# A change to a kernel

A Trainium2 kernel in Tile. Each change is traced through the code before it is run; then its result is given, and at the end why.

## The inputs

From the reference program:

~~~python
D_MODEL = 1024
BATCH = 1
SEQ = 1024
DEPTH = 1
MIX_WIDTH = D_MODEL
MLSTM_WIDTH = MIX_WIDTH // 2
ATTN_WIDTH = MIX_WIDTH - MLSTM_WIDTH
MLSTM_HEADS = 4
MLSTM_HEAD_DIM = MLSTM_WIDTH // MLSTM_HEADS
MLSTM_QKV_BLOCK = 4
MLSTM_CONV = 5
MLSTM_CHUNK = 64
ATTN_HEAD_DIM = 64
ATTN_HEADS = ATTN_WIDTH // ATTN_HEAD_DIM
DILATED_PATTERNS = ((128, 1), (512, 4), (2048, 16))
ATTN_BLOCK = 64
REL_BUCKETS = 32
REL_MAX_DIST = 1024
N_EXPERTS = 16
EC_CAPACITY_FACTOR = 2
D_FF_EXPERT = 2 * D_MODEL
NORM_EPS = 1e-6
N_MOD = 6
PROJ_WIDTHS = (MLSTM_WIDTH, MLSTM_WIDTH, MLSTM_HEADS, MLSTM_HEADS, MLSTM_HEADS, MLSTM_HEADS,
               ATTN_WIDTH, ATTN_WIDTH, ATTN_WIDTH)
PROJ_TOTAL = sum(PROJ_WIDTHS)
kernel_name = "hybrid_mlstm_dilated_attn_ec_moe"
~~~

The reference program's inputs, by name, type and shape:

~~~text
x: float32 [1, 1024, 1024]
c: float32 [1, 1024]
w_ada: float32 [1, 1024, 6144]
b_ada: float32 [1, 6144]
norm1_g: float32 [1, 1024]
w_in: float32 [1, 1024, 2576]
conv_w: float32 [1, 5, 512]
conv_b: float32 [1, 512]
w_q_blk: float32 [1, 128, 4, 4]
w_k_blk: float32 [1, 128, 4, 4]
w_v_blk: float32 [1, 128, 4, 4]
b_igate: float32 [1, 2, 4]
b_fgate: float32 [1, 2, 4]
mlstm_norm_g: float32 [1, 512]
mlstm_skip: float32 [1, 512]
q_norm_g: float32 [1, 64]
k_norm_g: float32 [1, 64]
rel_bias: float32 [32, 8]
w_out: float32 [1, 1024, 1024]
norm2_g: float32 [1, 1024]
w_router: float32 [1, 1024, 16]
b_router: float32 [1, 16]
w_gate: float32 [1, 16, 1024, 2048]
w_up: float32 [1, 16, 1024, 2048]
w_down: float32 [1, 16, 2048, 1024]
~~~

## The kernel

This version passes the check below. Parts that the changes do not touch are left out, as marked.

~~~python
import math
from contextlib import ExitStack
import numpy as np
import concourse.bass as bass
import concourse.tile as tile
from concourse import mybir
from concourse.masks import make_identity
F32 = mybir.dt.float32
F32R = mybir.dt.float32r
BF16 = mybir.dt.bfloat16
I32 = mybir.dt.int32
AF = mybir.ActivationFunctionType
OP = mybir.AluOpType
AX = mybir.AxisListType
PSUM = bass.MemoryType.PSUM
P = 128
S = 1024
D = 1024
NT = S // P
KT = D // P
ML = 512
MH = 4
AH = 8
AE = 64
NE = 16
FF = 2048
PROJ = 2576
EPS = 1e-6
NEG = -1.0e30
RB = 32
REL_MAX = 1024
F1LEN = 384
F2ROW = 128
F2LEN = 7 * F2ROW
TL = F1LEN + F2LEN
OHN = TL + F2ROW
GATE0 = 1024
Q0 = 1040
RING = 10
CUTS = 3
AT = (1, 3, 5, 7)
WHOLE = {"w_gate": 4, "w_up": 4, "w_down": 0}
def _bucket(rel):
    half = RB // 2
    exact = half // 2
    n = np.abs(rel)
    ratio = np.log(np.maximum(n, 1).astype(np.float32) / np.float32(exact)) / np.float32(math.log(REL_MAX / exact))
    large = np.minimum(exact + (ratio.astype(np.float32) * np.float32(half - exact)).astype(np.int32), half - 1)
    return np.where(rel > 0, half, 0) + np.where(n < exact, n, large)
def _onehot(rel, valid):
    oh = np.zeros((RB, rel.size), np.float32)
    oh[_bucket(rel), np.arange(rel.size)] = valid
    return oh
def shape_constants():
# ... lines 55 to 66 left out
    same = ex[:, None] == ex[None, :]
    seg_c = np.stack([same & (seg[:, None] < seg[None, :]), same], axis=1).astype(np.float32)
    return {"c_seg": np.ascontiguousarray(seg_c), "c_oh": np.ascontiguousarray(oh), "c_mask": np.ascontiguousarray(np.broadcast_to(mask, (AH, mask.size)))}
def bc(ap, n, offset=0):
    return bass.AP(tensor=ap.tensor, offset=ap.offset + offset, ap=[[0, n], [1, ap.shape[-1] - offset]])
def interleave(*streams):
    live = [[0.0, n, g, w] for n, (g, w) in enumerate(streams)]
    while live:
        s = min(live, key=lambda x: (x[0], x[1]))
        try:
            s[0] += next(s[2]) * s[3]
        except StopIteration:
            live.remove(s)
class K:
    def __init__(self, ctx, tc, I, out, dbg=None):
        self.ctx, self.tc, self.nc, self.I, self.out, self.dbg = ctx, tc, tc.nc, I, out, dbg or {}
    def pool(self, name, stack, bufs=1, space=None, side=None):
        kw = dict(name=name, bufs=bufs, reuse_waits="tile")
        if space is not None:
            kw["space"] = space
        if side is not None:
            kw["side"] = side
        return stack.enter_context(self.tc.tile_pool(**kw))
    def split(self, hi, lo, src):
        self.nc.scalar.activation(hi, src, AF.Copy)
        self.nc.vector.tensor_sub(lo, src, hi)
    def rsqrt(self, pool, out, ss, n, tag):
        nc = self.nc
        shp = list(ss.shape)
        v = pool.tile(shp, F32, name=tag + "_v")
        y = pool.tile(shp, F32, name=tag + "_y")
        t = pool.tile(shp, F32, name=tag + "_t")
        nc.vector.tensor_scalar(v, ss, 1.0 / n, EPS, op0=OP.mult, op1=OP.add)
        nc.vector.tensor_scalar(y.bitcast(I32), v.bitcast(I32), -0.5, 1597463007.0, op0=OP.mult, op1=OP.add)
        for it in range(3):
            nc.vector.tensor_mul(t, y, y)
            nc.vector.scalar_tensor_tensor(t, t, -0.5, v, op0=OP.mult, op1=OP.mult)
            nc.vector.scalar_tensor_tensor(out if it == 2 else y, t, 1.5, y, op0=OP.add, op1=OP.mult)
    def consts(self):
        nc, I = self.nc, self.I
        cp = self.cp
        self.ident = cp.tile([P, P], F32, name="ident")
        make_identity(nc, self.ident)
        self.ones = cp.tile([P, P], F32, name="ones")
        nc.vector.memset(self.ones, 1.0)
        self.c_sb = cp.tile([P, KT], F32, name="c_sb")
        nc.scalar.dma_start(out=self.c_sb, in_=I["c"].rearrange("o (p k) -> p (o k)", k=KT))
        self.sc = cp.tile([P, KT], F32, name="silu_c")
        self.w4 = self.tmp.tile([P, 3, MH, 4], F32, name="w4")
# ... lines 116 to 119 left out
        self.vcols = cp.tile([P, P], F32, name="vcols")
        self.amat = self.mc.tile([P, MH, P], F32, name="amat")
        self.bdv = self.mc.tile([P, MH, P], F32, name="bdv")
        self.mask = self.mc.tile([P, 2, P], F32, name="mask")
        self.gbias = self.mc.tile([36, 2], F32, name="gbias")
        self.gqk = cp.tile([P, AE], F32, name="gqk")
        self.modc = cp.tile([P, 4 * KT], F32, name="mod_cols")
        rows = self.tmp.tile([P, P], F32, name="vrows")
        nc.vector.memset(rows, 0.0)
        at = 0
# ... lines 130 to 135 left out
    def consts2(self):
        nc = self.nc
        ps = self.psA.tile([P, 512], F32, name="pa")
        nc.tensor.transpose(ps[:, :P], self.vrows, self.ident)
        nc.vector.tensor_copy(self.vcols, ps[:, :P])
    def vcol(self, name, i, n=1):
        a = self.vec_rows[name] + i
        return self.vcols[:, a:a + n]
    def phase_start(self):
        nc, I = self.nc, self.I
        self.hp = self.pool("hT", self.st_proj, side="right")
        self.hTh = self.hp.tile([P, KT, S], F32R, name="hTh")
        self.hTl = self.hp.tile([P, KT, S], F32R, name="hTl")
        self.wp = self.pool("w_in", self.st_proj, side="right")
        wada = I["w_ada"].rearrange("(p k) (j n) -> p k j n", k=KT, j=6)
        with ExitStack() as st:
            xp = self.pool("x_in", st)
            ss = xp.tile([P, NT], F32, name="ss1")
            rs = xp.tile([P, NT], F32, name="rs1")
            xT = xp.tile([P, KT, S], F32, name="xT")
            aws, his, los = [], [], []
            def ada_load(k):
                aw = xp.tile([P, KT, 2, P], F32, name="ada_w", bufs=2)
                for j in range(2):
                    nc.sync.dma_start(out=aw[:, :, j, :], in_=wada[:, :, j, P * k:P * (k + 1)])
                aws.append(aw)
            xs = [xp.tile([P, D], F32, name="x", bufs=NT) for _ in range(NT)]
# ... lines 163 to 173 left out
            for g in range(2):
# ... lines 175 to 177 left out
                for k in range(KT):
                    ps = self.psB.tile([P, 4, P], F32, name="pb")
# ... lines 180 to 185 left out
            def ada_acc(k):
                pcs.append(None)
                if k < 2:
                    accs.append(None)
                    pcs[k] = self.psB.tile([P, 512], F32, name="pb")
# ... lines 191 to 193 left out
                else:
                    accs.append(xp.tile([P, 2, P], F32, name="ada_acc", bufs=2))
# ... lines 196 to 199 left out
            for k in range(KT):
# ... lines 201 to 207 left out
                if pc is None:
                    pc = self.psB.tile([P, 512], F32, name="pb")
                    for j in range(2):
                        nc.tensor.matmul(pc[:, j:j + 1], accs[k][:, j, :], self.ones[:, 0:1], start=True, stop=True)
                mod = xp.tile([P, 2], F32, name="mod", bufs=2)
# ... lines 213 to 225 left out
        pss.append([self.psB.tile([P, 512], F32, name="pb") for _ in range(2)])
# ... lines 227 to 229 left out
        self.og = [self.yp.tile([P, S], F32, name="og", bufs=MH + 1) for h in range(MH)]
        self.mp = self.pool("mlstm_in", self.st_mp)
        self.xm = [self.mp.tile([P, S + 4], F32, name=f"xm{h}") for h in range(MH)]
        self.gcol = self.mp.tile([P, 3, NT, 2 * MH], F32, name="gcol")
# ... lines 234 to 245 left out
        if "hTh" in self.dbg:
            nc.sync.dma_start(out=self.dbg["hTh"], in_=self.hTh.bitcast(F32))
    def ada_sum(self, acc, aw, k0=0):
        nc = self.nc
        for j in range(aw.shape[1]):
            k = k0 + j
            if k == 0:
                nc.vector.tensor_scalar(acc, aw[:, j], self.sc[:, k:k + 1], None, op0=OP.mult)
            else:
                nc.vector.scalar_tensor_tensor(acc, aw[:, j], self.sc[:, k:k + 1], acc, op0=OP.mult, op1=OP.add)
    def xps(self, t):
        if t < 2:
            return self.psA.tile([P, 512], F32, name="pa")
        return self.psB.tile([P, 512], F32, name="pb")
    def mm3_stat(self, ps, wh, wl, k):
        nc = self.nc
        for b in range(2):
            nc.tensor.matmul(ps[b], wh, self.hTh[:, k, b * 512:(b + 1) * 512], start=(k == 0), stop=False)
        for b in range(2):
            nc.tensor.matmul(ps[b], wh, self.hTl[:, k, b * 512:(b + 1) * 512], start=False, stop=False)
        for b in range(2):
            nc.tensor.matmul(ps[b], wl, self.hTh[:, k, b * 512:(b + 1) * 512], start=False, stop=(k == KT - 1))
    def w_pair(self, c0, n, q):
        nc = self.nc
        wv = self.I["w_in"].rearrange("(k p) n -> p k n", p=P)
        raw = self.wp.tile([P, 2, 512], F32, name="wraw", bufs=2)
        nc.sync.dma_start(out=raw[:, :, :n], in_=wv[:, 2 * q:2 * q + 2, c0:c0 + n])
        h = self.wp.tile([P, 2, 512], F32R, name="wh", bufs=4)
        l = self.wp.tile([P, 2, 512], F32R, name="wl", bufs=4)
        self.split(h[:, :, :n], l[:, :, :n], raw[:, :, :n])
        return [h[:, 0, :], h[:, 1, :]], [l[:, 0, :], l[:, 1, :]]
    def w_chunk(self, c0, n):
        hi, lo = [], []
        for q in range(KT // 2):
            h, l = self.w_pair(c0, n, q)
            hi += h
            lo += l
        return hi, lo
    def gates_proj(self):
        nc, wp = self.nc, self.wp
        wv = self.I["w_in"].rearrange("(k p) n -> p k n", p=P)
        with ExitStack() as st:
            gp = self.pool("w_gates", st, side="right")
            raw = gp.tile([P, KT, 16], F32, name="wg_raw")
            nc.scalar.dma_start(out=raw, in_=wv[:, :, GATE0:GATE0 + 16])
            pad = gp.tile([P, KT, P], F32, name="wg_pad")
# ... lines 292 to 294 left out
            h = gp.tile([P, KT, P], F32R, name="wg_h")
            l = gp.tile([P, KT, P], F32R, name="wg_l")
            self.split(h, l, pad)
            ps = [self.psA.tile([P, 512], F32, name="pa") for _ in range(2)]
# ... lines 299 to 301 left out
    def proj_stream(self):
        nc = self.nc
        hTh, hTl = self.hTh, self.hTl
        for c in range(3):
            hi, lo = self.w_chunk(Q0 + ML * c, ML)
            for i in range(NT):
                ps = self.psA.tile([P, 512], F32, name="pa")
# ... lines 309 to 315 left out
                ev = self.wp.tile([P, ML], F32, name="ev")
# ... lines 317 to 325 left out
    def gate_stream(self):
        nc = self.nc
        hi, lo = self.w_chunk(512, 512)
        for t in range(MH):
            ps = [self.psA.tile([P, 512], F32, name="pa") for _ in range(2)]
            for k in range(KT):
                self.mm3_stat(ps, hi[k][:, t * P:(t + 1) * P], lo[k][:, t * P:(t + 1) * P], k)
                if k % 2:
                    yield 2.6
            for b in range(2):
                s = self.wp.tile([P, 512], F32, name="ev")
                nc.scalar.activation(s, ps[b], AF.Sigmoid)
                y = self.og[t][:, b * 512:(b + 1) * 512]
                nc.vector.tensor_mul(y, y, s)
            if "ym" in self.dbg:
                nc.sync.dma_start(out=self.dbg["ym"][t * P:(t + 1) * P, :], in_=self.og[t])
    def mlstm_consts(self):
        nc, I = self.nc, self.I
# ... lines 344 to 353 left out
        bm = tp.tile([P, 32, 4], F32, name="bmask")
# ... lines 355 to 359 left out
        for h in range(MH):
            bts = []
            for q in range(3):
                dst = self.bdv[:, h, :] if q == 2 else tp.tile([P, P], F32, name="bd", bufs=2)
                nc.vector.tensor_mul(dst.rearrange("p (g j) -> p g j", j=4), bm,
                                     self.w4[:, q, h, :][:, None, :].to_broadcast([P, 32, 4]))
                if q < 2:
                    ps = self.psB.tile([P, 512], F32, name="pb")
                    nc.tensor.transpose(ps[:, :P], dst, self.ident)
                    bt = tp.tile([P, P], F32, name=f"bdT{q}")
                    nc.vector.tensor_copy(bt, ps[:, :P])
                    bts.append(bt)
            ps = self.psB.tile([P, 512], F32, name="pb")
            nc.tensor.matmul(ps[:, :P], bts[0], bts[1], start=True, stop=True)
            nc.scalar.activation(self.amat[:, h, :], ps[:, :P], AF.Copy, scale=1.0 / math.sqrt(P))
    def mlstm_gates(self):
        nc, tc, cw = self.nc, self.tc, self.cw
        R = lambda tag: cw.tile([36, S], F32, name="row_" + tag, tag=tag, bufs=self.tags[tag])
# ... lines 378 to 409 left out
        mp = cw.tile([36, NT], F32, name="mprev")
# ... lines 411 to 417 left out
        for j, x in ((0, r_), (4, wi), (1, c_), (3, ws), (2, em)):
# ... lines 419 to 426 left out
            else:
                ps = self.psB.tile([P, 512], F32, name="pb")
# ... lines 429 to 433 left out
    def mlstm_conv(self, h):
        nc = self.nc
        xm = self.xm[h]
        a = self.cw.tile([P, S], F32, name="xc", bufs=2)
        cw = lambda j: self.vcol("conv_w", 4 * j + h)
        nc.vector.tensor_scalar(a, xm[:, 0:S], cw(0), self.vcol("conv_b", h), op0=OP.mult, op1=OP.add)
        for j in range(1, 5):
            nc.vector.scalar_tensor_tensor(a, xm[:, j:j + S], cw(j), a, op0=OP.mult, op1=OP.add)
        nc.scalar.activation(a, a, AF.Silu)
        return a
    def mlstm_stream(self):
        nc, cw = self.nc, self.cw
        E1 = P + 1
        T = lambda tag, shape=None: cw.tile(shape or [P, S], F32, name="m_" + tag, tag=tag, bufs=self.tags[tag])
# ... lines 448 to 450 left out
        for h in range(MH):
            xc, xm = xcs[h], self.xm[h]
            q = T("q")
            for b in range(2):
                ps = self.psB.tile([P, 512], F32, name="pb")
# ... lines 456 to 461 left out
            for b in range(2):
                ps = self.psB.tile([P, 4, P], F32, name="pb")
# ... lines 464 to 467 left out
                ps = self.psB.tile([P, 4, P], F32, name="pb")
# ... lines 469 to 473 left out
            W, QW_, KW, DEC = [], [], [], []
            for d in range(2):
# ... lines 476 to 483 left out
                dec = cw.tile([P, NT], F32, name="dec", bufs=4)
# ... lines 485 to 491 left out
            for b in range(2):
                ps = self.psB.tile([P, 4, P], F32, name="pb")
# ... lines 494 to 505 left out
            C = [None, None]
            for s in range(NT):
                if s < NT - 1:
                    u = self.psB.tile([P, 512], F32, name="pb")
# ... lines 510 to 513 left out
                n = self.psB.tile([P, 512], F32, name="pb")
# ... lines 515 to 520 left out
                if s < NT - 1:
                    for d in range(2):
                        c = s if d == 0 else NT - 1 - s
                        cn = cw.tile([P, E1], F32, name=f"C{d}", bufs=2)
# ... lines 525 to 529 left out
                den = cw.tile([P, 2], F32, name="den", bufs=4)
# ... lines 531 to 542 left out
            ss = cw.tile([P, NT], F32, name="ss", bufs=2)
            nc.vector.tensor_reduce(ss, sq, axis=AX.X, op=OP.add)
            rs = cw.tile([P, NT], F32, name="rs", bufs=2)
# ... lines 546 to 548 left out
            for b in range(2):
                ps = self.psB.tile([P, 4, P], F32, name="pb")
# ... lines 551 to 555 left out
    def attn_tables(self):
        nc, I, tc = self.nc, self.I, self.tc
        self.tab_d = tc.dram_tile([AH, TL], F32, name="tab_d")
        tp = self.tmp
        rb = tp.tile([RB, AH], F32, name="rb")
        nc.scalar.dma_start(out=rb, in_=I["rel_bias"])
        mk = tp.tile([AH, OHN], F32, name="mk")
        nc.scalar.dma_start(out=mk, in_=I["c_mask"])
        gq = tp.tile([P, 2, AE], F32, name="gq", tag="bd", bufs=2)
        for j, n in enumerate(("q_norm_g", "k_norm_g")):
            nc.scalar.dma_start(out=gq[:, j], in_=bc(I[n].rearrange("(o e) -> o e", o=1), P))
        for c0 in range(0, OHN, 512):
            n = min(512, OHN - c0)
            oh = tp.tile([RB, 512], F32, name="oh")
            nc.scalar.dma_start(out=oh[:, :n], in_=I["c_oh"][:, c0:c0 + n])
            yield
            ps = self.psB.tile([P, 512], F32, name="pb")
# ... lines 573 to 576 left out
        m = tp.tile([AH, F2ROW], F32, name="tm")
        nc.vector.tensor_max(m, a4, a16)
        e = tp.tile([AH, 2, F2ROW], F32, name="te")
# ... lines 580 to 584 left out
        nc.vector.tensor_add(a4, e[:, 0], m)
        nc.scalar.dma_start(out=self.tab_d, in_=mk[:, :TL])
        nc.vector.scalar_tensor_tensor(self.gqk, gq[:, 0], 1.0 / math.sqrt(AE), gq[:, 1], op0=OP.mult, op1=OP.mult)
    def attn_pair_load(self, hp):
        nc = self.nc
        cols = slice(P * hp, P * (hp + 1))
        qk = self.aa.tile([P, 2, NT, P], F32, name="qk", bufs=2)
        for j in range(2):
            nc.sync.dma_start(out=qk[:, j], in_=self.qkv_d[j, :, cols].rearrange("(i p) n -> p i n", p=P))
        vd = self.qkv_d[2][:, cols]
        vn = self.aa.tile([P, NT + 1, P], F32, name="vn", bufs=2)
        nc.sync.dma_start(out=vn[0:64, 0, :], in_=vd[0:64, :])
        nc.sync.dma_start(out=vn[:, 1:NT, :], in_=vd[64:S - 64, :].rearrange("(j p) n -> p j n", p=P))
        nc.sync.dma_start(out=vn[0:64, NT, :], in_=vd[S - 64:S, :])
        vs = self.aa.tile([P, 4, 2, P], F32, name="vs", bufs=2)
        for u in range(2):
            for bl in range(2):
                nc.sync.dma_start(out=vs[64 * bl:64 * bl + 64, :, u, :],
                                  in_=vd.rearrange("(a b c) n -> b a c n", b=4, c=4)[2 * u + bl])
        tb = self.tab_d
        tabs = []
        for h in (2 * hp, 2 * hp + 1):
            raw = self.aa.tile([P, 3, 256], F32, name="t_raw", tag="qk_sq")
            nc.sync.dma_start(out=raw[:, 0], in_=bass.AP(tensor=tb.tensor, offset=tb.offset + h * TL + 1, ap=[[1, P], [1, 256]]))
            for u in range(2):
                for bl in range(2):
                    o = tb.offset + h * TL + F1LEN + (3 - 2 * bl - u) * F2ROW + 1
                    nc.sync.dma_start(out=raw[bl::2, 1 + u], in_=bass.AP(tensor=tb.tensor, offset=o, ap=[[1, 64], [F2ROW, 4], [1, 64]]))
            t1 = self.aa.tile([P, 256], F32, name="t1", bufs=4)
            t2 = self.aa.tile([P, 2, 4, 64], F32, name="t2", bufs=4)
            nc.scalar.activation(t1, raw[:, 0, ::-1], AF.Copy)
            nc.scalar.activation(t2.rearrange("p u b a -> p (u b) a"), raw[:, 1:3].rearrange("p u (b a) -> p (u b) a", a=64)[:, :, ::-1], AF.Copy)
            tabs.append((t1, t2))
        self.pairs[hp] = dict(qk=qk, vn=vn, vs=vs, tabs=tabs)
    def attn_pair_norm(self, hp):
        nc = self.nc
        qk = self.pairs[hp]["qk"]
        x = qk.rearrange("p j i (h e) -> p (j i h) e", e=AE)
        n = 2 * NT * 2
        ss = self.aa.tile([P, n], F32, name="qk_ss", bufs=2)
        for j in range(2):
            sq = self.aa.tile([P, NT, P], F32, name="qk_sq")
            nc.scalar.activation(sq, qk[:, j], AF.Square)
            nc.vector.tensor_reduce(ss[:, j * n // 2:(j + 1) * n // 2], sq.rearrange("p i (h e) -> p (i h) e", e=AE), axis=AX.X, op=OP.add)
        rs = self.aa.tile([P, n], F32, name="qk_rs", bufs=2)
        self.rsqrt(self.aa, rs, ss, AE, "qkn")
        for j in (1, 0):
            y = x[:, j * n // 2:(j + 1) * n // 2, :]
            nc.vector.tensor_mul(y, y, rs[:, j * n // 2:(j + 1) * n // 2, None].to_broadcast([P, n // 2, AE]))
        nc.gpsimd.tensor_mul(y, y, self.gqk[:, None, :].to_broadcast([P, n // 2, AE]))
    def attn_pair_T(self, hp):
        nc, aw = self.nc, self.aw
        qk = self.pairs[hp]["qk"]
        T = [(aw.tile([P, S], F32R, name="qT", bufs=4), aw.tile([P, S], F32R, name="kTh", bufs=4),
              aw.tile([AE, S], F32R, name="kTl", bufs=4)) for _ in range(2)]
        self.pairs[hp]["T"] = T
        for b in range(2):
            t = slice(b * 512, (b + 1) * 512)
            for j in (1, 0):
                ps = self.ptp.tile([P, 4, P], F32, name="tp")
                for i in range(4):
                    nc.tensor.transpose(ps[:, i, :], qk[:, j, 4 * b + i, :], self.ident)
                pf = ps.rearrange("p a b -> p (a b)")
                for z in range(2):
                    qT, kh, kl = T[z]
                    x = pf[AE * z:AE * (z + 1)]
                    if j == 0:
                        nc.scalar.activation(qT[:AE, t], x, AF.Copy)
                        nc.vector.tensor_sub(qT[AE:, t], x, qT[:AE, t])
                    else:
                        nc.scalar.activation(kh[:AE, t], x, AF.Copy)
                        nc.scalar.activation(kh[AE:, t], x, AF.Copy)
                        nc.vector.tensor_sub(kl[:, t], x, kh[:AE, t])
                yield 0.9
    def attn_cols(self, order, i):
        if order == 0:
            return (64, 256) if i == 0 else (0, 192) if i == NT - 1 else (0, 256)
        return (0, 256)
    def attn_A(self, u):
        nc, aw, st = self.nc, self.aw, self.st
        h, order, g = u["h"], u["order"], u["g"]
        pr = self.pairs[h // 2]
        qT, kh, kl = pr["T"][h % 2]
        q8 = qT.rearrange("p (n u c) -> p c u n", u=2, c=4)
        t1, t2 = pr["tabs"][h % 2]
        kh4 = kh.rearrange("p (a b c) -> p c b a", b=4, c=4)
        kl4 = kl.rearrange("p (a b c) -> p c b a", b=4, c=4)
        sp = self.psp.tile([P, 2, 256], F32, name="sp")
        u["p"] = pt = [aw.tile([P, 256], F32, name="p", bufs=6) for _ in range(2)]
        for j in range(2):
            i = 2 * g + j
            if order == 0:
                w0 = min(max(P * i - 64, 0), S - 256)
                ql, kwh, kwl = qT[:, i * P:(i + 1) * P], kh[:, w0:w0 + 256], kl[:, w0:w0 + 256]
            else:
                ql, kwh, kwl = q8[:, i // 2, i % 2], kh4[:, i // 2], kl4[:, i // 2]
            nc.tensor.matmul(sp[:, j, :], ql, kwh, start=True, stop=False)
            nc.tensor.matmul(sp[:, j, :], ql[:AE], kwl, start=False, stop=True)
        for j in range(2):
            i = 2 * g + j
            c0, c1 = self.attn_cols(order, i)
            s0 = 64 if order == 0 and i == NT - 1 else 0
            tab = t1 if order == 0 else t2[:, i % 2].rearrange("p b a -> p (b a)")
            nc.vector.tensor_tensor_reduce(pt[j][:, c0:c1], sp[:, j, s0:s0 + c1 - c0], tab[:, c0:c1], -1.0, -NEG, OP.add, OP.min,
                                           st[:, order, 0, i, h:h + 1])
        for j in range(2):
            i = 2 * g + j
            c0, c1 = self.attn_cols(order, i)
            nc.scalar.activation(pt[j][:, c0:c1], pt[j][:, c0:c1], AF.Exp, bias=st[:, order, 0, i, h:h + 1], scale=-1.0, accum_out=st[:, order, 1, i, h:h + 1])
    def attn_B(self, u):
        nc, aw = self.nc, self.aw
        order, g, pt = u["order"], u["g"], u["p"]
        tp = self.ptp.tile([P, 2, 2, P], F32, name="tp")
        u["ts"] = ts = aw.tile([P, 2, 2, P], F32, name="pT", bufs=3)
# ... lines 699 to 706 left out
        A = slice(0, P)
# ... lines 708 to 718 left out
    def attn_C(self, us):
        nc = self.nc
        hp, order, g = us[0]["h"] // 2, us[0]["order"], us[0]["g"]
        pair = self.pairs[hp]
        op = self.pop.tile([P, 512], F32, name="op")
# ... lines 724 to 740 left out
    def attn_merge(self, hp, psum):
# ... lines 742 to 744 left out
        x = mg.tile([P, NT, 2, 2], F32, name="st_out")
# ... lines 746 to 748 left out
        y = mg.tile([P, NT, 2, 2], F32, name="st_in")
        nc.sync.dma_start(out=y, in_=sd.rearrange("(i p) q h -> p i q h", p=P))
        for _ in range(4):
# ... lines 752 to 754 left out
        T = lambda n: mg.tile([P, NT, 2], F32, name=n)
        M, l, l_ = T("mM"), T("ml"), T("ml2")
        e = mg.tile([P, 2, 2, NT], F32, name="me")
# ... lines 758 to 770 left out
        ps = psum()
        nc.tensor.transpose(ps[:32, :P], e.rearrange("p o h i -> p (o h i)"), self.ident)
        w = mg.tile([32, P], F32, name="mw")
# ... lines 774 to 777 left out
        for o in range(2):
            t = self.m1.tile([P, S], F32, name="wb", tag="xin", bufs=2)
# ... lines 780 to 782 left out
        for _ in range(4):
# ... lines 784 to 792 left out
    def phase_attn(self, st):
        self.aw = aw = self.pool("attn_work", st, side="right")
# ... lines 795 to 797 left out
        self.st = self.yap.tile([P, 2, 2, NT, AH], F32, name="stats")
        self.O2 = {}
        psum = lambda: self.ptp.tile([P, 512], F32, name="tp")
        for _ in self.attn_pair_T(0):
            pass
        units = [dict(h=2 * hp + z, order=o, g=g) for hp in range(AH // 2) for o in range(2) for g in range(4) for z in range(2)]
        n = len(units)
        side = []
        for s in range(n + 3):
            if s < n:
                u = units[s]
                if s % 16 == 0:
                    self.O2[s // 16] = self.m1.tile([P, S], F32, name="O2", tag="xTh", bufs=2)
                if s % 16 == 2 and s // 16 < 3:
                    self.attn_pair_norm(s // 16 + 1)
                if s % 16 == 4 and s // 16 < 2:
                    self.attn_pair_load(s // 16 + 2)
                if s % 16 == 8 and s // 16 < 3:
                    side.append(self.attn_pair_T(s // 16 + 1))
                self.attn_A(u)
            if s == 48:
                side.append(self.ada_rows(aw, psum))
            if 0 <= s - 2 < n:
                self.attn_B(units[s - 2])
# ... lines 822 to 833 left out
    def ada_stream(self):
        nc = self.nc
        wada = self.I["w_ada"].rearrange("(p k) n -> p k n", k=KT)
        for q in range(2 * KT):
            c = (KT + q) * 256
            acc = self.cw.tile([P, 256], F32, name="ada_acc2")
            for k in range(0, KT, 2):
                aw = self.cw.tile([P, 2, 256], F32, name="ada_w2", bufs=3)
# ... lines 842 to 845 left out
            ps = self.psB.tile([P, 512], F32, name="pb")
# ... lines 847 to 850 left out
    def ada_rows(self, pool, psum):
        nc, I = self.nc, self.I
        rows = self.rp.tile([P, 3 * D], F32, name="rows")
        self.gate2 = self.m1.tile([P, D], F32, name="gate2")
        g2 = self.aa.tile([P, D], F32, name="g2row", tag="qk_sq")
        nc.scalar.dma_start(out=g2, in_=bc(I["norm2_g"].rearrange("(o n) -> o n", o=1), P))
        for c in range(8):
            t = slice(c * 512, (c + 1) * 512)
            col = pool.tile([P, 4, P], F32, name="col_b")
            nc.gpsimd.tensor_copy(col, self.modc[:, 4 * c:4 * c + 4][:, :, None].to_broadcast([P, 4, P]))
            yield
            ps = psum()
            for j in range(4):
                nc.tensor.matmul(ps[:, j * P:(j + 1) * P], col[:, j], self.ident, start=True, stop=True)
            if c // 2 == 2:
                nc.vector.scalar_tensor_tensor(rows[:, t], ps, 1.0, g2[:, (c % 2) * 512:(c % 2 + 1) * 512], op0=OP.add, op1=OP.mult)
            else:
                dst = self.gate2[:, (c % 2) * 512:(c % 2 + 1) * 512] if c >= 6 else rows[:, t]
                nc.scalar.activation(dst, ps, AF.Copy)
            yield
        self.gate1, self.B2, self.A2 = (rows[:, j * D:(j + 1) * D] for j in range(3))
    def route_consts(self, ps):
        nc, I, rt = self.nc, self.I, self.rt
        self.iota1 = rt.tile([P, P], F32, name="iota1")
        nc.gpsimd.iota(self.iota1, pattern=[[1, P]], base=1, channel_multiplier=0, allow_small_or_imprecise_dtypes=True)
        self.segm = rt.tile([P, 2, P], F32, name="segm")
        nc.scalar.dma_start(out=self.segm, in_=I["c_seg"])
        self.lg = rt.tile([P, NT, NE], F32, name="logits")
        self.aff = rt.tile([P, NT, 32], F32, name="aff")
        nc.gpsimd.memset(self.aff, 0.0)
        self.affT = rt.tile([P, 2, P], F32, name="affT")
        self.R = rt.tile([P, NT, NE, 5], BF16, name="route_rhs")
        col = rt.tile([P, NE], F32, name="iota_p")
# ... lines 884 to 887 left out
        wr = rt.tile([P, KT, NE], F32, name="w_router", tag="r_work", bufs=2)
        nc.scalar.dma_start(out=wr, in_=I["w_router"].rearrange("(k p) e -> p k e", p=P))
        br = rt.tile([P, NE], F32, name="b_router", tag="iota_p")
        nc.scalar.dma_start(out=br, in_=bc(I["b_router"].rearrange("(o n) -> o n", o=1), P))
        ac = rt.tile([P, KT], F32, name="a2_col")
        nc.vector.scalar_tensor_tensor(ac, self.modc[:, 2 * KT:3 * KT], 1.0, self.vcol("norm2_g", 0, KT), op0=OP.add, op1=OP.mult)
        self.wra = rt.tile([P, KT, NE], F32, name="wra")
        nc.vector.tensor_mul(self.wra, wr, ac[:, :, None].to_broadcast([P, KT, NE]))
        for k in range(KT):
            col = rt.tile([P, P], F32, name="col_b2", tag="bit_a", bufs=2)
# ... lines 898 to 900 left out
        self.brow = rt.tile([P, NE], F32, name="brow")
        nc.vector.tensor_add(self.brow, ps[:, :NE], br)
        yield
    def out_tail(self, i, x1, ss):
        nc, m1 = self.nc, self.m1
        s = m1.tile([P, 1], F32, name="s2", bufs=2)
        nc.vector.tensor_add(s, ss[:, 0, i:i + 1], ss[:, 1, i:i + 1])
        rs = m1.tile([P, 1], F32, name="rs2", bufs=NT)
        self.rsqrt(m1, rs, s, D, "n2")
        h2 = m1.tile([P, D], F32, name="h2", tag="xin", bufs=2)
# ... lines 911 to 921 left out
        hT = m1.tile([P, KT, P], F32, name="x1T", tag="xTh", bufs=2)
        for b in range(2):
            ps = self.psm.tile([P, 4, P], F32, name="pm")
# ... lines 925 to 928 left out
        ps = self.psm.tile([P, 512], F32, name="pm")
# ... lines 930 to 933 left out
    def phase_out(self):
        nc, I, tc, m1 = self.nc, self.I, self.tc, self.m1
        psum = lambda: self.psm.tile([P, 512], F32, name="pm")
# ... lines 937 to 939 left out
        ss = m1.tile([P, 2, NT], F32, name="ss2")
        with ExitStack() as st:
            wo = self.pool("w_out", st, side="right")
            W, mh, raw = [], [], []
            def w_load(k):
                raw.append(self.rp.tile([P, D], F32, name="wo_raw", bufs=2))
                nc.sync.dma_start(out=raw[-1], in_=wv[:, k, :])
            def prep(k):
# ... lines 948 to 952 left out
                wh, wl = (wo.tile([P, D], F32R, name=f"wo{n}{k}") for n in "hl")
# ... lines 954 to 957 left out
                h = wo.tile([P, S], F32R, name=f"mix{k}")
                l = (self.yp if k < MH else self.yap).tile([P, S], F32R, name="mix_l", tag="og" if k < MH else "ya", bufs=MH + 1)
                self.split(h, l, src[k])
                mh.append((h, l))
            def mm(ps, i, c, k):
                t, n = slice(i * P, (i + 1) * P), slice(c * 512, (c + 1) * 512)
                wh, wl = W[k]
                h, l = mh[k]
                nc.tensor.matmul(ps, h[:, t], wh[:, n], start=(k == 0), stop=False)
                nc.tensor.matmul(ps, h[:, t], wl[:, n], start=False, stop=False)
                nc.tensor.matmul(ps, l[:, t], wh[:, n], start=False, stop=(k == KT - 1))
            X = {}
            def x_load(i):
                X[i] = wo.tile([P, D], F32, name="xres", bufs=4)
                nc.sync.dma_start(out=X[i], in_=I["x"][i * P:(i + 1) * P, :])
            def epilogue(i, c, ps):
                x, t = X[i][:, c * 512:(c + 1) * 512], slice(c * 512, (c + 1) * 512)
                nc.vector.tensor_add(x, ps, x)
                sq = self.rp.tile([P, 512], BF16, name="sq2", tag="wo_raw", bufs=2)
                nc.scalar.activation(sq, x, AF.Square, accum_out=ss[:, c, i:i + 1])
                nc.sync.dma_start(out=self.out[i * P:(i + 1) * P, t], in_=x)
                if "x1" in self.dbg:
                    nc.sync.dma_start(out=self.dbg["x1"][i * P:(i + 1) * P, t], in_=x)
# ... lines 981 to 1007 left out
            def pump(n):
                for _ in range(n):
                    if side and next(side[0], 1):
                        side.pop(0)
            def finish(i, when):
                g = self.out_tail(i, X[i], ss)
                next(g)
                at(when[0], lambda: (next(g), x_load(i + 4) if i < 4 else None))
                at(when[1], lambda: next(g))
# ... lines 1017 to 1044 left out
            for x in side:
                for _ in x:
                    pass
    def bitonic(self, a, b, rows):
        nc = self.nc
        d = P // 2
# ... lines 1051 to 1061 left out
    def route_sort(self, i0, n):
# ... lines 1063 to 1067 left out
        rows = slice(r0, r0 + 32 * n)
        mx = rt.tile([P, 4], F32, name="r_mx", bufs=2)[:, :n]
# ... lines 1070 to 1072 left out
        sm = rt.tile([P, 4], F32, name="r_sm", bufs=2)[:, :n]
# ... lines 1074 to 1079 left out
        ps = self.psm.tile([P, 512], F32, name="pm")
# ... lines 1081 to 1083 left out
        w = rt.tile([P, 2, 64], F32, name="r_work", bufs=2)[rows]
        t = rt.tile([P, 2, 64], F32, name="r_top", bufs=2)[rows]
# ... lines 1086 to 1094 left out
        a = rt.tile([P, P], F32, name="bit_a", bufs=2)
        b = rt.tile([P, P], F32, name="bit_b", bufs=2)
# ... lines 1097 to 1117 left out
    def route_gates(self):
        nc, R = self.nc, self.R
        aff = self.aff[:, :, 0:NE]
        x = self.rt.tile([P, NT, NE], F32, name="r_part", tag="bit_b", bufs=2)
        nc.gpsimd.tensor_copy(R[:, :, :, 2], aff)
        nc.gpsimd.tensor_sub(x, aff, R[:, :, :, 2])
        nc.gpsimd.tensor_copy(R[:, :, :, 3], x)
        nc.gpsimd.tensor_sub(R[:, :, :, 4], x, R[:, :, :, 3])
    def route_select(self):
        nc, rt = self.nc, self.rt
        for _ in self.route_sort(6, 2):
            pass
        self.route_gates()
        thr = rt.tile([P, 1], F32, name="thr")
# ... lines 1132 to 1134 left out
        m = self.m2.tile([P, 4, P], F32, name="sel", tag="y")
        nc.vector.tensor_scalar(m[:, 0:2], self.affT, thr, None, op0=OP.is_gt)
        nc.vector.tensor_scalar(m[:, 2:4], self.affT, thr, None, op0=OP.is_equal)
        cnt = rt.tile([P, 4], F32, name="r_cnt")
        nc.vector.tensor_reduce(cnt, m, axis=AX.X, op=OP.add)
        cum = rt.tile([P, 4], F32, name="r_cum")
# ... lines 1141 to 1144 left out
        ps = self.psm.tile([P, 512], F32, name="pm")
        nc.tensor.matmul(ps[:, :4], self.segm[:, 0], cnt, start=True, stop=False)
        nc.tensor.matmul(ps[:, :4], self.segm[:, 1], cum, start=False, stop=True)
        base = rt.tile([P, 4], F32, name="r_base")
        nc.vector.tensor_copy(base, ps[:, :4])
        sc = self.m2.tile([P, 4, P], F32, name="r_scan", tag="hid")
# ... lines 1151 to 1154 left out
        ps = self.psm.tile([P, 4, P], F32, name="pm")
        for g in range(2):
            nc.tensor.transpose(ps[:, g], sc[:, g], self.ident)
        self.slot = rt.tile([P, NT, 32], F32, name="slot")
        nc.vector.tensor_copy(self.slot, ps[:, 0:2].rearrange("p g (s e) -> p (g s) e", e=32))
    def route_expert(self, e, psum):
        nc, rt = self.nc, self.rt
        oh = self.m2.tile([P, NT, P], BF16, name="oh", bufs=2)
        sl = self.slot[:, :, e]
        self.tc.keep_in_program_order(nc.vector.tensor_tensor(oh, self.iota1[:, None, :].to_broadcast([P, NT, P]), sl[:, :, None].to_broadcast([P, NT, P]), OP.is_equal))
        ps = psum()
        for i in range(NT):
            nc.tensor.matmul(ps[:, :5], oh[:, i], self.R[:, i, e], start=(i == 0), stop=(i == NT - 1))
        idx = rt.tile([P, 1], I32, name="idx", bufs=3)
        rg = rt.tile([P, 5], F32, name="rg", bufs=3)
# ... lines 1170 to 1172 left out
        xin = self.m1.tile([P, D], F32, name="xin", bufs=2)
        nc.gpsimd.indirect_dma_start(out=xin, out_offset=None, in_=self.h2_d,
                                     in_offset=bass.IndirectOffsetOnAxis(ap=idx[:, :1], axis=0))
        return dict(idx=idx, gate=rg[:, 0:1], xin=xin)
    def pieces(self):
        for e in range(NE):
            for name, x in (("w_gate", e), ("w_up", e), ("w_down", e - 1)):
                if x >= 0:
                    yield from ((name, x, i) for i in range(8))
        yield from (("w_down", NE - 1, i) for i in range(8))
    def feed(self, queue=None):
        name, e, i = next(self.flow, (None, 0, 0))
        if name:
            t = self.ring.tile([P, FF], F32, name="w")
            w = self.I[name][e]
            k = w.shape[0] // P
            dma = (queue or self.nc.sync).dma_start(out=t.rearrange("p (a n) -> p a n", a=k // 8),
                                                    in_=w.rearrange("(p k) n -> p k n", k=k)[:, i * k // 8:(i + 1) * k // 8, :])
            if queue:
                self.tc.keep_in_program_order(dma)
            self.fed.append((t, WHOLE.get(name) == i))
    def cut(self):
# ... lines 1195 to 1199 left out
        else:
            h = self.m2.tile([P, FF], F32R, name="wh", bufs=CUTS)
            l = self.m2.tile([P, FF], F32R, name="wl", bufs=CUTS)
# ... lines 1203 to 1206 left out
    def mm(self, xs, n, first, last):
        nc = self.nc
        w, l = self.ready.pop(0)
        (xf, xh, xl), ps = xs, n
        N = len(ps) * 512
# ... lines 1212 to 1220 left out
    def expert_xT(self, u, b, psum):
        nc = self.nc
        if b == 0:
            u["xT"] = (self.m2.tile([P, 2, P], F32, name="xTf"), self.m1.tile([P, KT, P], F32R, name="xTh", bufs=2),
                       self.m2.tile([P, KT, P], F32R, name="xTl"))
        f, h, l = u["xT"]
        ps = psum()
# ... lines 1228 to 1233 left out
    def expert_up(self, u, name, psum):
        nc = self.nc
        f, h, l = u["xT"]
        ps = u["ps_" + name] = [psum() for _ in range(4)]
        j = int(name == "w_up")
        for k in range(KT):
            self.mm((f[:, j:j + 1], h[:, k:k + 1], l[:, k:k + 1]), ps, k == 0, k == KT - 1)
            yield k
    def expert_hT(self, u, b, psum):
        nc = self.nc
        h = self.m2.tile([P, 4, P], F32R, name="hTh", bufs=4)
        l = self.m2.tile([P, 4, P], F32R, name="hTl", bufs=4)
        ps = psum()
# ... lines 1247 to 1249 left out
        if b == WHOLE["w_down"] // 2:
            u["hTf"] = f = self.m2.tile([P, 2, P], F32, name="hTf")
# ... lines 1252 to 1254 left out
    def expert_down(self, u, psum):
        nc = self.nc
        ps = [psum() for _ in range(2)]
# ... lines 1258 to 1262 left out
        y = self.m2.tile([P, D], F32, name="y")
# ... lines 1264 to 1268 left out
    def phase_experts(self):
        nc = self.nc
        sets = [lambda: self.psx.tile([P, 512], F32, name="px"), lambda: self.psy.tile([P, 512], F32, name="py")]
        self.flow, self.fed, self.ready = self.pieces(), [], []
        for _ in range(RING - 2):
            self.feed()
        u = self.route_expert(0, sets[1])
        for _ in range(2):
            self.feed(nc.gpsimd)
        for _ in range(CUTS - 1):
# ... lines 1279 to 1282 left out
        for e in range(NE):
            X, Y = sets[e % 2], sets[1 - e % 2]
# ... lines 1285 to 1288 left out
            u["hid"] = hid = self.m2.tile([P, FF], F32, name="hid")
# ... lines 1290 to 1308 left out
        for _ in self.expert_down(p, Y):
            pass
def body(tc, I, out, dbg=None, stop=None):
    with ExitStack() as ctx:
# ... lines 1313 to 1323 left out
        k.qkv_d = tc.dram_tile([3, S, ML], F32, name="qkv_d")
# ... lines 1325 to 1331 left out
        k.ya = [k.yap.tile([P, S], F32, name="ya", bufs=MH + 1) for i in range(MH)]
        st_r, st_aa = ExitStack(), ExitStack()
        k.aa = k.pool("attn_in", st_aa)
        k.pairs = {}
        gs = k.gate_stream()
        for _ in range(4):
            next(gs)
        k.attn_pair_load(0)
        for _ in range(4):
            next(gs)
        k.attn_pair_norm(0)
        k.attn_pair_load(1)
        for _ in gs:
# ... lines 1345 to 1372 left out
_INS = ["x", "c", "w_ada", "b_ada", "norm1_g", "w_in", "conv_w", "conv_b", "w_q_blk", "w_k_blk", "w_v_blk",
        "b_igate", "b_fgate", "mlstm_norm_g", "mlstm_skip", "q_norm_g", "k_norm_g", "rel_bias", "w_out",
        "norm2_g", "w_router", "b_router", "w_gate", "w_up", "w_down"]
_SQUEEZE = {n for n in _INS if n not in ("c", "rel_bias")}
def arrays_of(inputs):
    a = {}
    for n in _INS:
        v = np.ascontiguousarray(inputs[n])
        a[n] = v.reshape(v.shape[1:]) if n in _SQUEEZE else v
    a.update(shape_constants())
    return a
def kernel(**inputs):
    import concourse.bacc as _bacc
    from concourse.bass_utils import run_bass_kernel_spmd as _run
    nc = _bacc.Bacc("TRN2", target_bir_lowering=False, num_devices=1)
    arrays = {f"in_{n}_dram": a for n, a in arrays_of(inputs).items()}
    I = {n[3:-5]: nc.dram_tensor(n, a.shape, mybir.dt.from_np(a.dtype), kind="ExternalInput").ap() for n, a in arrays.items()}
    out = nc.dram_tensor("out_0_dram", (S, D), F32, kind="ExternalOutput").ap()
    with tile.TileContext(nc) as tc:
        body(tc, I, out)
    r = _run(nc, [arrays], core_ids=[0])
    return r.results[0]["out_0_dram"].reshape(1, S, D)
~~~

## The check

Each version is built for the chip and then run in the instruction-level simulator with its race detector on. The run must end, and the outputs must be finite and agree with the reference within bounds. A version can fail by a data race, a semaphore race, a deadlock, NaN or inf, wrong values, a read of memory that it has not written, or a refusal by the build. The simulator fills memory that was never written with NaN and refuses most reads of bytes that still belong to an earlier tile. Tile gives a tile its slot at its first write; tiles of one tag take their slots in the order in which the code first writes them, while other ready work may be reordered; a deadlock over slots is found when the kernel is built.

## Change 1, to the kernel above

~~~diff
--- before.py
+++ after.py
@@ -585,37 +585,41 @@
         nc.vector.tensor_add(a4, e[:, 0], m)
         nc.scalar.dma_start(out=self.tab_d, in_=mk[:, :TL])
         nc.vector.scalar_tensor_tensor(self.gqk, gq[:, 0], 1.0 / math.sqrt(AE), gq[:, 1], op0=OP.mult, op1=OP.mult)
-    def attn_pair_load(self, hp):
-        nc = self.nc
-        cols = slice(P * hp, P * (hp + 1))
-        qk = self.aa.tile([P, 2, NT, P], F32, name="qk", bufs=2)
+    def attn_load_qk(self, hp):
+        nc = self.nc
+        qk = self.aa.tile([P, 2, NT, P], F32, name="qk")
         for j in range(2):
-            nc.sync.dma_start(out=qk[:, j], in_=self.qkv_d[j, :, cols].rearrange("(i p) n -> p i n", p=P))
-        vd = self.qkv_d[2][:, cols]
-        vn = self.aa.tile([P, NT + 1, P], F32, name="vn", bufs=2)
+            nc.sync.dma_start(out=qk[:, j], in_=self.qkv_d[j, :, P * hp:P * (hp + 1)].rearrange("(i p) n -> p i n", p=P))
+        self.pairs[hp] = dict(qk=qk)
+    def attn_load_1(self, hp):
+        nc, tb = self.nc, self.tab_d
+        vd = self.qkv_d[2][:, P * hp:P * (hp + 1)]
+        vn = self.aa.tile([P, NT + 1, P], F32, name="vn")
         nc.sync.dma_start(out=vn[0:64, 0, :], in_=vd[0:64, :])
         nc.sync.dma_start(out=vn[:, 1:NT, :], in_=vd[64:S - 64, :].rearrange("(j p) n -> p j n", p=P))
         nc.sync.dma_start(out=vn[0:64, NT, :], in_=vd[S - 64:S, :])
-        vs = self.aa.tile([P, 4, 2, P], F32, name="vs", bufs=2)
+        raw = self.aa.tile([P, 2, 256], F32, name="t_raw", tag="qk_sq")
+        t1 = self.aa.tile([P, 2, 256], F32, name="t1")
+        nc.sync.dma_start(out=raw, in_=bass.AP(tensor=tb.tensor, offset=tb.offset + 2 * hp * TL + 1, ap=[[1, P], [TL, 2], [1, 256]]))
+        nc.scalar.activation(t1, raw[:, :, ::-1], AF.Copy)
+        self.pairs[hp].update(vn=vn, t1=t1)
+    def attn_load_2(self, hp):
+        nc, tb = self.nc, self.tab_d
+        vd = self.qkv_d[2][:, P * hp:P * (hp + 1)]
+        raw = self.aa.tile([P, 2, 2, 256], F32, name="t_raw2", tag="qk_sq")
+        t2 = self.aa.tile([P, 2, 2, 4, 64], F32, name="t2")
+        for z in range(2):
+            for u in range(2):
+                for bl in range(2):
+                    o = tb.offset + (2 * hp + z) * TL + F1LEN + (3 - 2 * bl - u) * F2ROW + 1
+                    nc.sync.dma_start(out=raw[bl::2, z, u], in_=bass.AP(tensor=tb.tensor, offset=o, ap=[[1, 64], [F2ROW, 4], [1, 64]]))
+        vs = self.aa.tile([P, 4, 2, P], F32, name="vs")
         for u in range(2):
             for bl in range(2):
                 nc.sync.dma_start(out=vs[64 * bl:64 * bl + 64, :, u, :],
                                   in_=vd.rearrange("(a b c) n -> b a c n", b=4, c=4)[2 * u + bl])
-        tb = self.tab_d
-        tabs = []
-        for h in (2 * hp, 2 * hp + 1):
-            raw = self.aa.tile([P, 3, 256], F32, name="t_raw", tag="qk_sq")
-            nc.sync.dma_start(out=raw[:, 0], in_=bass.AP(tensor=tb.tensor, offset=tb.offset + h * TL + 1, ap=[[1, P], [1, 256]]))
-            for u in range(2):
-                for bl in range(2):
-                    o = tb.offset + h * TL + F1LEN + (3 - 2 * bl - u) * F2ROW + 1
-                    nc.sync.dma_start(out=raw[bl::2, 1 + u], in_=bass.AP(tensor=tb.tensor, offset=o, ap=[[1, 64], [F2ROW, 4], [1, 64]]))
-            t1 = self.aa.tile([P, 256], F32, name="t1", bufs=4)
-            t2 = self.aa.tile([P, 2, 4, 64], F32, name="t2", bufs=4)
-            nc.scalar.activation(t1, raw[:, 0, ::-1], AF.Copy)
-            nc.scalar.activation(t2.rearrange("p u b a -> p (u b) a"), raw[:, 1:3].rearrange("p u (b a) -> p (u b) a", a=64)[:, :, ::-1], AF.Copy)
-            tabs.append((t1, t2))
-        self.pairs[hp] = dict(qk=qk, vn=vn, vs=vs, tabs=tabs)
+        nc.scalar.activation(t2.rearrange("p z u b a -> p (z u b) a"), raw.rearrange("p z u (b a) -> p (z u b) a", a=64)[:, :, ::-1], AF.Copy)
+        self.pairs[hp].update(vs=vs, t2=t2)
     def attn_pair_norm(self, hp):
         nc = self.nc
         qk = self.pairs[hp]["qk"]
@@ -635,8 +639,8 @@
     def attn_pair_T(self, hp):
         nc, aw = self.nc, self.aw
         qk = self.pairs[hp]["qk"]
-        T = [(aw.tile([P, S], F32R, name="qT", bufs=4), aw.tile([P, S], F32R, name="kTh", bufs=4),
-              aw.tile([AE, S], F32R, name="kTl", bufs=4)) for _ in range(2)]
+        kl = aw.tile([P, S], F32R, name="kTl", bufs=2)
+        T = [(aw.tile([P, S], F32R, name="qT", bufs=4), aw.tile([P, S], F32R, name="kTh", bufs=4), kl) for _ in range(2)]
         self.pairs[hp]["T"] = T
         for b in range(2):
             t = slice(b * 512, (b + 1) * 512)
@@ -646,15 +650,16 @@
                     nc.tensor.transpose(ps[:, i, :], qk[:, j, 4 * b + i, :], self.ident)
                 pf = ps.rearrange("p a b -> p (a b)")
                 for z in range(2):
-                    qT, kh, kl = T[z]
-                    x = pf[AE * z:AE * (z + 1)]
+                    qT, kh, _ = T[z]
+                    own, other = slice(AE * z, AE * (z + 1)), slice(AE * (1 - z), AE * (2 - z))
+                    x = pf[own]
                     if j == 0:
-                        nc.scalar.activation(qT[:AE, t], x, AF.Copy)
-                        nc.vector.tensor_sub(qT[AE:, t], x, qT[:AE, t])
+                        nc.scalar.activation(qT[own, t], x, AF.Copy)
+                        nc.vector.tensor_sub(qT[other, t], x, qT[own, t])
                     else:
-                        nc.scalar.activation(kh[:AE, t], x, AF.Copy)
-                        nc.scalar.activation(kh[AE:, t], x, AF.Copy)
-                        nc.vector.tensor_sub(kl[:, t], x, kh[:AE, t])
+                        nc.scalar.activation(kh[own, t], x, AF.Copy)
+                        nc.scalar.activation(kh[other, t], x, AF.Copy)
+                        nc.vector.tensor_sub(kl[own, t], x, kh[own, t])
                 yield 0.9
     def attn_cols(self, order, i):
         if order == 0:
@@ -666,7 +671,7 @@
         pr = self.pairs[h // 2]
         qT, kh, kl = pr["T"][h % 2]
         q8 = qT.rearrange("p (n u c) -> p c u n", u=2, c=4)
-        t1, t2 = pr["tabs"][h % 2]
+        z = slice(AE * (h % 2), AE * (h % 2 + 1))
         kh4 = kh.rearrange("p (a b c) -> p c b a", b=4, c=4)
         kl4 = kl.rearrange("p (a b c) -> p c b a", b=4, c=4)
         sp = self.psp.tile([P, 2, 256], F32, name="sp")
@@ -679,12 +684,12 @@
             else:
                 ql, kwh, kwl = q8[:, i // 2, i % 2], kh4[:, i // 2], kl4[:, i // 2]
             nc.tensor.matmul(sp[:, j, :], ql, kwh, start=True, stop=False)
-            nc.tensor.matmul(sp[:, j, :], ql[:AE], kwl, start=False, stop=True)
+            nc.tensor.matmul(sp[:, j, :], ql[z], kwl[z], start=False, stop=True)
         for j in range(2):
             i = 2 * g + j
             c0, c1 = self.attn_cols(order, i)
             s0 = 64 if order == 0 and i == NT - 1 else 0
-            tab = t1 if order == 0 else t2[:, i % 2].rearrange("p b a -> p (b a)")
+            tab = pr["t1"][:, h % 2] if order == 0 else pr["t2"][:, h % 2, i % 2].rearrange("p b a -> p (b a)")
             nc.vector.tensor_tensor_reduce(pt[j][:, c0:c1], sp[:, j, s0:s0 + c1 - c0], tab[:, c0:c1], -1.0, -NEG, OP.add, OP.min,
                                            st[:, order, 0, i, h:h + 1])
         for j in range(2):
@@ -800,6 +805,7 @@
         psum = lambda: self.ptp.tile([P, 512], F32, name="tp")
         for _ in self.attn_pair_T(0):
             pass
+        self.attn_load_qk(1)
         units = [dict(h=2 * hp + z, order=o, g=g) for hp in range(AH // 2) for o in range(2) for g in range(4) for z in range(2)]
         n = len(units)
         side = []
@@ -808,12 +814,17 @@
                 u = units[s]
                 if s % 16 == 0:
                     self.O2[s // 16] = self.m1.tile([P, S], F32, name="O2", tag="xTh", bufs=2)
-                if s % 16 == 2 and s // 16 < 3:
-                    self.attn_pair_norm(s // 16 + 1)
-                if s % 16 == 4 and s // 16 < 2:
-                    self.attn_pair_load(s // 16 + 2)
-                if s % 16 == 8 and s // 16 < 3:
-                    side.append(self.attn_pair_T(s // 16 + 1))
+                hp = s // 16
+                if s % 16 == 4 and hp:
+                    self.attn_load_2(hp)
+                if s % 16 == 2 and hp < 3:
+                    self.attn_pair_norm(hp + 1)
+                if s % 16 == 8 and hp < 3:
+                    side.append(self.attn_pair_T(hp + 1))
+                if s % 16 == 13 and hp < 2:
+                    self.attn_load_qk(hp + 2)
+                if s % 16 == 12 and hp < 3:
+                    self.attn_load_1(hp + 1)
                 self.attn_A(u)
             if s == 48:
                 side.append(self.ada_rows(aw, psum))
@@ -1336,11 +1347,12 @@
         gs = k.gate_stream()
         for _ in range(4):
             next(gs)
-        k.attn_pair_load(0)
+        k.attn_load_qk(0)
+        k.attn_load_1(0)
         for _ in range(4):
             next(gs)
         k.attn_pair_norm(0)
-        k.attn_pair_load(1)
+        k.attn_load_2(0)
         for _ in gs:
             pass
         k.st_proj.close()
~~~

### Trace

1. Hunks in the diff's order:
- `attn_pair_load` becomes `attn_load_qk`, `attn_load_1` (vn, `t1`) and `attn_load_2` (vs, `t2`). Tags `qk`, `vn`, `vs`, `t1`, `t2` drop to the pool default. `t_raw` is now [P,2,256], `t_raw2` is [P,2,2,256], both in tag `qk_sq`.
- `attn_pair_T`: one `kTl` [P,S] per pair, bufs=2; head z places its halves by `own`/`other`.
- `attn_A`: the second matmul uses `ql[z]`, `kwl[z]`; tables come from `pr["t1"]`, `pr["t2"]`.
- `phase_attn`: `attn_load_qk(1)` before the loop; loads at s%16 = 4, 12 and 13.
- `body`: `attn_load_qk(0)`, `attn_load_1(0)`, the norm, then `attn_load_2(0)`.

2. Names. `self.pairs[hp] = dict(qk=qk)` must precede both `.update` calls. Pair 0: set in `body` before its other loads. Pair 1: set before the loop, updated at s=12 and s=20. Pair 2: set at s=13, updated at 28 and 36. Pair 3: set at 29, updated at 44 and 52. First uses: `t1` of pair 1 at s=16, `t2` of pair 1 at s=24, `t2` of pair 3 at s=56. Each is traced after its load. The norms at s=2, 18, 34 find `qk` from before the loop, s=13 and s=29.

3. Table shapes. `raw` [P,2,256] takes `[[1, P], [TL, 2], [1, 256]]`, the same count, and the row step `TL` moves from head 2hp to 2hp+1. For `t_raw2`, `bl::2` for bl=0,1 covers all 128 partitions, and z,u cover the middle dims, so every byte that the copy into `t2` reads is written. `t2[:, h % 2, i % 2]` matches (z,u). The `::-1` runs over 64 within each b, as the removed line did. This closes.

4. Do the half-swapped operands compute the same product? For z=1, `qT[64:128]` is hi and `qT[0:64]` is q−hi; `kh` holds k hi in both halves. The K=128 matmul gives (q hi + q lo)·k hi. The second takes `ql[64:128]` and `kwl[64:128]`, which is q hi · k lo, written by `nc.vector.tensor_sub(kl[own, t], x, kh[own, t])`. Both operands start at partition 64, a legal row position by the Trainium skill's tensor engine page. Each `tensor_sub` has one PSUM and one SBUF input, so the two-SBUF-input quadrant hang does not apply. The two heads use separate `sp` tiles of 2*256*4 = 2048 bytes, one bank each, so different row tiles of the two heads do not share a bank while both tiles are live. This closes.

5. Space: five tags lose buffers, `kTl` goes from 4 to 2 buffers of 4 KiB, and `t_raw2` is 2*2*256*4 = 4096 bytes, equal to `qk_sq` [P,8,128]. No growth in that slot.

6. Single `vn` and `t1`: is the old pair still to be read, in code order, when `attn_load_1` writes? Order-0 units of pair 0 are s=0..7; `t1` is last read in `attn_A` at s=7. `attn_B` for unit 7 is at s=9. The loop bound `n + 3` points to `attn_C` three steps behind, thus s=10; the call itself is left out. The load is at s=12, after it. For `vs`/`t2`, units 8..15: `t2` ends at s=15, `attn_C` for unit 15 would fall at s=18, and the load is at s=20. These close on that lag.

7. Single `qk`: pair hp+1 must have been transposed before `attn_load_qk(hp+2)` at s%16=13. `attn_pair_T` is appended at 8 and has four yields, each after its transposes. At one advance per step the sections fall at 8, 9, 10, 11. The advance of `side` is left out. At one per step the old `qk` is finished with two steps before the new write.

8. Tag `qk_sq`, pool default of one buffer. Users in code order are now raw(0), the two sq tiles of norm(0), raw2(0); then norms at 2, 18, 34, `t_raw` at 12, 28, 44, `t_raw2` at 20, 36, 52. Each of these is written and read out inside one call, so each releases before the next needs it. One user is different: `g2 = self.aa.tile([P, D], F32, name="g2row", tag="qk_sq")` in `ada_rows`, a generator appended at s=48. It is written at the generator's first advance and read only at `if c // 2 == 2`, that is c=4 and c=5. Before the change the last other `qk_sq` user was norm(3) at s=34. Now `attn_load_2(3)` at s=52 writes `t_raw2` in that slot.

9. Where are the reads of `g2`? Each c yields once after `col` and once after its matmuls and evacuation. Advance 1 stops after `col` of c=0; the evacuation of chunk c runs in advance 2c+2. So c=4 is in advance 10, c=5 in advance 12. At one advance per step from s=48, those are s=57 and s=59. The `side` list should be empty by 48, since pair 3's transposes began at s=40. Sixteen yields and the final return make 17 advances; steps 48..66 offer 19, which fits one per step.

10. Does that order only delay, or close a cycle? `t_raw2`(3) cannot take the slot until `g2` is released, after the c=5 `scalar_tensor_tensor`. Reordering might run that instruction ahead of the waiting `attn_A`. It reads `ps = psum()`, a tile of `self.ptp`, tag `tp`, first written by chunk 5's matmul at s=59. `attn_B` also takes `self.ptp.tile([P, 2, 2, P], F32, name="tp")`. Unit 56 (pair 3, order 1, g=0) reaches `attn_B` at s=58, one step earlier, so its `tp` must be written first.

11. What does that `tp` wait for? It should hold transposes of `pt`, since `u["ts"]` is its `pT` copy; the transposing lines are left out. `pt` of unit 56 is written by `tensor_tensor_reduce` in `attn_A` with `pr["t2"]`. `t2`(3) is written by the activation from `raw`, which is `t_raw2`(3). The chain is: chunk 5's `tp` after unit 56's `tp`; that after `p`(56); that after `t2`(3); that after `t_raw2`(3); that after the release of `g2`; that after chunk 5's read of its `tp`. It is a closed cycle, and no engine choice or reordering of ready work breaks it, since the tag order of `tp` is fixed.

12. How far does it rest on the hidden rate? At two advances per step chunk 5 falls at s=53, where `attn_B` handles unit 51, which does not need `t2`(3), and the cycle opens. At one per step or fewer it stays closed. The count in step 9 and the four-step transposes in step 7 favour one.

13. Weighing. The table addressing, the head halves and the other single buffers close. The remaining fault is the shared one-buffer `qk_sq`: `g2` stays live across the load at s=52, and the `tp` order ties its release to that load. It would be found while the kernel is built, before any wrong value could appear. The forecast is a slot deadlock, with the unseen advance rate as the main doubt.

Verdict before the run: it deadlocks (chance of passing: 20 in 100).

### Result

The version deadlocked.

~~~text
DeadlockException: Deadlock detected!
Tile col_b2_5644 (needed by I-5645, InstTensorCopy from kernel.py::909) is waiting for a slot of tag 'bit_a' of pool 'route' (bufs=2); all of that tag's slots are held by col_b2_5545, col_b2_5607.
Tile wo_raw_5472 (needed by I-5473, InstDMACopy from kernel.py::957) is waiting for a slot of tag 'wo_raw' (without tag= or offset=, a tile's tag is its name) of pool 'rows' (bufs=2); all of that tag's slots are held by wo_raw_5448, wo_raw_5450.
Tile t_raw2_5028 (needed by I-5030, InstDMACopy from kernel.py::615) is waiting for a slot of tag 'qk_sq' of pool 'attn_in' (bufs=1); all of that tag's slots are held by g2row_4935.
Tile col_b_5318 (needed by I-5319, InstTensorCopy from kernel.py::871) is waiting for a slot of tag 'col_b' (without tag= or offset=, a tile's tag is its name) of pool 'attn_work' (bufs=1); all of that tag's slots are held by col_b_5264.
Tile sp_5266 (needed by I-5269, InstMatmult from kernel.py::686) is waiting for a slot of tag 'sp' (without tag= or offset=, a tile's tag is its name) of pool 'ps_s' (bufs=3); all of that tag's slots are held by sp_5160, sp_5198, sp_5236.
If the tiles on a line above must be live at the same time, raise bufs= for their tag or give some of them another tag.
  line 1403, in kernel: with tile.TileContext(nc) as tc:
~~~

## Trying a fix

Steps 8 to 11 found it: in the message `t_raw2_5028`, wanted by I-5030, waits for `qk_sq` (bufs=1), held by `g2row_4935`; the `sp_5266` and `col_b_5318` lines fit the closed chain. `g2` needs a slot apart from the short-lived `qk_sq` tiles.

~~~diff
--- before.py
+++ after.py
@@ -864,5 +864,5 @@
         rows = self.rp.tile([P, 3 * D], F32, name="rows")
         self.gate2 = self.m1.tile([P, D], F32, name="gate2")
-        g2 = self.aa.tile([P, D], F32, name="g2row", tag="qk_sq")
+        g2 = self.aa.tile([P, D], F32, name="g2row")
         nc.scalar.dma_start(out=g2, in_=bc(I["norm2_g"].rearrange("(o n) -> o n", o=1), P))
         for c in range(8):
~~~

With its own tag, `g2` no longer holds back `t_raw2` of pair 3, so the cycle opens at any advance rate. The remaining `qk_sq` tiles are each read out inside one call. The new slot costs 4 KiB per partition in `attn_in`, where the change freed about 22.5 KiB, so space should suffice. The main risk is a second fault that the deadlock hid, such as a slot order in the left-out `attn_C` lines. Chance of passing: 87 in 100.

The patched version passed the check.

The run confirms the cause: with `g2` in a slot of its own the build ends and the check passes; the patched version was not run on a chip. The patch cures the fault and adds no order. It gives up 4 KiB per partition of the 22.5 KiB that the change freed in `attn_in`. The printed code shows no other tile held across yields in `qk_sq`.

## Why change 1 failed

The rule that decides the case comes from the message and the check's slot rule: a one-slot tag cannot pass to a later tile before its holder's last read, so that read must not depend on work that needs the later tile. In the kernel before the change the last other `qk_sq` tile was norm(3)'s, at s=34, before `g2`, so nothing queued behind it.

On a chip. The build stops while the instructions are being ordered, so no program exists and nothing reaches a chip.

The trace in hindsight. The forecast was right. Step 8 decided it, and its counts hold: norms at 2, 18, 34; `t_raw2` at 20, 36, 52. So do those of step 9: c=4 in advance 10, c=5 in advance 12.

Steps 6, 7, 9, 10, 11 and 12 rested on left-out lines: the lag of `attn_C`, the rate of `side`, the contents of `attn_B`. The results settle that a cycle ran through the shared slot, since the patched version changes only that; they do not settle that it closed through `tp` as step 11 has it, because the message lists `col_b` and `sp` and not `tp`.

To carry over. When a change adds a tile to a one-slot tag, list the users of that tag in the order of their first writes, generators included, and check that each one's last read does not depend on work that needs a tile of the tag written after it.
